# A change to a kernel

A Trainium2 kernel in raw Bass. Each change is traced through the code before it is run; then its result is given, and at the end why.

## The inputs

From the reference program:

~~~python
D_MODEL = 1024
BATCH = 1
SEQ = 256
DEPTH = 2
N_META = 16
EXPAND = 2
D_INNER = EXPAND * D_MODEL
BLOCK = 128
ROPE_THETA = 10000.0
EPS = 1e-6
NEG_INF = -1e30
MLA_HEADS = 8
MLA_Q_RANK = 384
MLA_KV_RANK = 256
MLA_NOPE = 128
MLA_ROPE = 64
MLA_QK = MLA_NOPE + MLA_ROPE
MLA_V = 128
MLA_WIDTH = MLA_HEADS * MLA_V
SWA_HEADS = 8
SWA_KV_HEADS = 2
SWA_REP = SWA_HEADS // SWA_KV_HEADS
SWA_HEAD_DIM = 128
SWA_WINDOW = 128
SWA_WIDTH = SWA_HEADS * SWA_HEAD_DIM
SWA_KV_WIDTH = SWA_KV_HEADS * SWA_HEAD_DIM
LRU_WIDTH = D_INNER
LRU_BLOCKS = 16
LRU_BLOCK_DIM = LRU_WIDTH // LRU_BLOCKS
LRU_C = 8.0
CONV_WIDTH = 4
CONV_PAD_LEFT = 2
CONV_PAD_RIGHT = 1
EVEN_SPLITS = (MLA_Q_RANK, MLA_KV_RANK, MLA_ROPE, SWA_WIDTH, SWA_KV_WIDTH, SWA_KV_WIDTH, D_INNER)
EVEN_IN = MLA_Q_RANK + MLA_KV_RANK + MLA_ROPE + SWA_WIDTH + 2 * SWA_KV_WIDTH + D_INNER
ODD_SPLITS = (LRU_WIDTH, D_INNER)
ODD_IN = LRU_WIDTH + D_INNER
N_EVEN = (DEPTH + 1) // 2
N_ODD = DEPTH // 2
CHUNK = 64
def setup_inputs(seed=0):
    out = dict(first_inputs(seed))
    for name, value in second_inputs(seed + 1).items():
        if name != "x":
            out[name + "_2"] = value
    return out
def setup_inputs(seed=0):
    import zlib
    import numpy as np
    out = dict(_drawn_inputs(seed))
    spreads = {}
    factors = {'norm_g': 7.154,
     'mla_g_q_lat': 8.0,
     'mla_g_kv_lat': 8.0,
     'mla_g_qn': 8.0,
     'mla_g_kn': 8.0,
     'swa_g_qn': 8.0,
     'swa_g_kn': 8.0,
     'swa_sink': 8.0,
     'lru_b_a': 64.0,
     'lru_b_x': 62.419,
     'lb_logits_2': 200.0,
     'hgrn_norm_2': 200.0,
     'lru_conv_b': 8.0,
     'ffn1_norm_2': 8.0,
     'ffn1_w_gate_2': 7.73,
     'ffn1_w_up_2': 7.203,
     'ffn1_w_down_2': 7.214,
     'mix_norm_2': 36.601,
     'pool_w_2': 5.001,
     'pool_scale_2': 51.553,
     'w_pool_proj_2': 4.983,
     'ffn2_norm_2': 8.0,
     'ffn2_w_gate_2': 7.696,
     'ffn2_w_up_2': 7.245,
     'ffn2_w_down_2': 7.247,
     'w_hgrn_proj_2': 3.05}
    for name, (base, spread) in spreads.items():
        noise = np.random.default_rng([zlib.crc32(name.encode()), seed]).standard_normal(out[name].shape)
        drawn = base * np.exp(spread * noise) if base else spread * noise
        out[name] = jnp.asarray(drawn.astype(out[name].dtype))
    for name, factor in factors.items():
        out[name] = (out[name] * factor).astype(out[name].dtype)
    return out
~~~

## The kernel

This version passes the check below. Parts that the changes do not touch are left out, as marked.

~~~python
from contextlib import ExitStack, contextmanager
import numpy as np
import concourse.bass as bass
from concourse import mybir
F32 = mybir.dt.float32
F32R = mybir.dt.float32r
U32 = mybir.dt.uint32
ALU = mybir.AluOpType
ACT = mybir.ActivationFunctionType
AX_X = mybir.AxisListType.X
P = 128
D = 1024
DC = D // P
# ... lines 14 to 16 left out
T2 = SEQ
EPS = 1e-6
LAYERS = 2
NEVER = -1e30
RING = 6
RAW = 3
LEAD = 4
# ... lines 24 to 26 left out
FFN_SLABS = 3 * FF
HEADS = 4
HD = HEADS * T2
LEVELS = (1, 2, 4, 8, 16, 32, 64, 128)
M_F, M_I, M_Q, M_U, M_OG, M_G, M_PW, M_MIX = 0, 4, 8, 12, 16, 20, 32, 37
MIX_SLABS = M_MIX + 2 * DC
LAYER_SLABS = 2 * FFN_SLABS + MIX_SLABS + 1
POOL_PAD = 16
MIX_TILES = 28
# ... lines 36 to 54 left out
C2 = 211
C_F1, C_MX, C_F2, C_PS, C_HN, C_LAYER = 0, 8, 16, 24, 28, 32
# ... lines 57 to 59 left out
    def at(self, k):
        return Slab(self.turn + (self.slot + k) // RING, (self.slot + k) % RING)
# ... lines 62 to 64 left out
class Count:
    def __init__(self, eng, sem):
        self.eng, self.sem, self.base, self.k = eng, sem, 0, 0
    def up(self, ins):
        ins.then_inc(self.sem, 1)
        self.k += 1
    def wait(self):
        self.eng.wait_ge(self.sem, self.base + self.k)
    def step(self, ins):
        self.up(ins)
        self.wait()
    @contextmanager
    def loop(self, i, trips, per):
        start = self.base + self.k
        self.base, self.k = start + i * per, 0
        yield
        assert self.k == per, f"{self.k} in a turn, not {per}"
        self.base, self.k = start + trips * per, 0
def f32(ap):
    return ap.bitcast(F32)
def program(nc, stream, x0, cols, rope, mats, band, levels, inv_count, out):
    slabs = stream.shape[0]
    ncols = cols.shape[1]
    with ExitStack() as ctx:
        def sb(name, shape, dt=F32):
            return ctx.enter_context(nc.sbuf_tensor(name, shape, dt))
        def sem(name):
            return ctx.enter_context(nc.semaphore(name))
        PS = ctx.enter_context(nc.psum_tensor("PS", [P, 8, 512], F32))
# ... lines 94 to 97 left out
        zf = sb("zf", [P, DC, T1])
        YH = sb("YH", [P, 16, T1], F32R)
        YL = sb("YL", [P, 16, T1], F32R)
# ... lines 101 to 107 left out
        C = sb("C", [P, ncols])
        ones = sb("ones", [P, P])
        warm = sb("warm", [P, 2])
        lb = sb("lb", [P, 12, LAYERS, HEADS])
        sp = sb("sp", [P, 4, 32])
# ... lines 113 to 120 stand in the diff
        taken = [0]
        def part(*dims):
            n = int(np.prod(dims))
            ap = work[:, taken[0]:taken[0] + n]
            taken[0] += n
            assert taken[0] <= work.shape[1], taken[0]
            if len(dims) == 2:
                return ap.rearrange("p (a b) -> p a b", a=dims[0])
            if len(dims) == 3:
                return ap.rearrange("p (a b c) -> p a b c", a=dims[0], b=dims[1])
            return ap
# ... lines 132 to 145 left out
        SB = [zflat[:, b * 3 * (T1 + 1):(b + 1) * 3 * (T1 + 1)].rearrange("p (a k) -> p a k", a=3) for b in range(2)]
# ... lines 147 to 150 left out
        XC = part(2, 4, T1)
        LA, LW, LI = part(2, 8, T1), part(2, 8, T1), part(2, 8, T1)
        GR, GS = part(2, 4, T2), part(4, T2)
        ptmp = part(T1)
        HS = zf[:, 0:2, :]
# ... lines 156 to 162 stand in the diff
        og = part(HD)
        gt = part(16, T2)
        u, wa, wb = (part(4, POOL_PAD + T2) for _ in range(3))
        rsb, rsc = part(T2), part(2)
        nH, nL = YH[:, DC:2 * DC, :], YL[:, DC:2 * DC, :]
        dH, dL = YH[:, 0:4, 0:T2], YL[:, 0:4, 0:T2]
        pH, pL = YH[:, 4:8, 0:T2], YL[:, 4:8, 0:T2]
        M = fz
        landed = [sem(f"landed{i}") for i in range(RAW)]
        hi_ready, lo_ready, w_used = sem("hi_ready"), sem("lo_ready"), sem("w_used")
        x_loaded, p_loaded, c_loaded, x_ready = sem("x_loaded"), sem("p_loaded"), sem("c_loaded"), sem("x_ready")
        consts, warm_ready = sem("consts"), sem("warm_ready")
# ... lines 175 to 179 left out
        dve_step, act_step, pool_step = sem("dve_step"), sem("act_step"), sem("pool_step")
        lb_d, lb_a = sem("lb_d"), sem("lb_a")
        tile_out, v_out = sem("tile_out"), sem("v_out")
# ... lines 183 to 191 left out
        sp_d, sp_a = sem("sp_d"), sem("sp_a")
        xcd_ready, xcp_ready, xhi_ready, xlo_ready, pre_done = sem("xcd_ready"), sem("xcp_ready"), sem("xhi_ready"), sem("xlo_ready"), sem("pre_done")
# ... lines 194 to 204 stand in the diff
        sums_ready = sem("sums_ready")
        xhi_done, xlo_done, xsq_ready, xss_ready = sem("xhi_done"), sem("xlo_done"), sem("xsq_ready"), sem("xss_ready")
# ... lines 207 to 214 left out
        def layer_slab(lay, k):
            return Slab(lay * LAYER_TURNS + TURN2, SLOT2).at(k)
        K_FFN = (0, FFN_SLABS + MIX_SLABS)
# ... lines 218 to 248 left out
        def _(sp):
            sp.dma_start(X[:], x0).then_inc(x_loaded, 16)
            sp.dma_start(ident[:], mats[:, 2, :]).then_inc(p_loaded, 16)
            sp.dma_start(C[:], cols).then_inc(p_loaded, 16)
# ... lines 253 to 261 left out
            for c in range(DC):
                sp.wait_ge(out_ready, c + 1)
                sp.dma_start(out[:, c, :], zf[:, c, 0:T2]).then_inc(stored, 16)
            sp.wait_ge(stored, 16 * DC)
        @block.gpsimd
        def _(pool):
            step = Count(pool, pool_step)
            pool.memset(ones[:], 1.0).then_inc(consts, 1)
            pool.memset(warm[:], 1.0).then_inc(warm_ready, 1)
# ... lines 271 to 278 stand in the diff
            step.step(pool.memset(U[:], 0.0))
# ... lines 280 to 296 left out
            def low_in(g, r):
                n, a = 4 * g + r, r % 2
                pool.wait_ge(xhi_ready, n + 1)
                pool.tensor_tensor(hL[:, a, :], XC[:, g % 2, r, :], f32(hH[:, a, :]), ALU.subtract).then_inc(xlo_ready, 1)
# ... lines 301 to 321 left out
            step.up(pool.memset(wa[:], 0.0))
            step.step(pool.memset(wb[:], 0.0))
            pool.memset(u[:], 0.0).then_inc(u2_clear, 1)
# ... lines 325 to 331 stand in the diff
                step.step(pool.tensor_tensor(wa[:, 2:4, B0:], wb[:, 2:4, B0:], wb[:, 2:4, B0 - 4:-4], ALU.add))
                step.step(pool.tensor_tensor(wb[:, 3, B0:], wa[:, 3, B0:], wa[:, 3, B0 - 8:-8], ALU.add))
                for g in range(4):
                    w = (wa, wb)[g % 2]
                    step.up(pool.tensor_tensor(w[:, g, B0:], w[:, g, B0:], inv[:, g, :], ALU.mult))
                step.wait()
                for g in range(4):
                    w = (wa, wb)[g % 2]
                    last = pool.tensor_tensor(wa[:, g, B0:], w[:, g, B0:], u[:, g, B0:], ALU.subtract)
                last.then_inc(d_ready, 1)
        def tree(buf, m):
            v = buf[:, :].rearrange("p (b two m) -> p b two m", two=2, m=m)
# ... lines 344 to 349 stand in the diff
            else:
                eng.wait_ge(xcp_ready, 2 * g + r - 1)
        @block.scalar
        def _(act):
            step = Count(act, act_step)
            def split(s):
                act.wait_ge(landed[s.slot % RAW], (s.turn * (RING // RAW) + s.slot // RAW + 1) * 16)
                if not (isinstance(s.turn, int) and s.turn == 0):
                    act.wait_ge(w_used, s.n - RING + 1)
                act.activation(w_hi[:, s.slot, :], raw[:, s.slot % RAW, :], ACT.Copy).then_inc(hi_ready, 1)
            def norm(v, xr, T, xo):
                for c in range(DC):
                    if xr is not None:
                        act.wait_ge(x_ready, xr + c // 2 + 1)
                    act.activation(zf[:, c, 0:T], X[:, c, xo:xo + T], ACT.Square).then_inc(sq_ready, 1)
# ... lines 365 to 371 left out
            def norm_hi(v, T):
                for c in range(DC):
                    act.wait_ge(zf_ready, v * DC + c + 1)
                    act.activation(zH[:, c, 0:T], zf[:, c, 0:T], ACT.Copy).then_inc(zhi_ready, 1)
            def enter(xr, col, last=False):
                def square(j):
                    act.wait_ge(x_ready, xr + j + 1)
                    act.activation(zf[:, 2 * j:2 * j + 2, 0:T2], X[:, 2 * j:2 * j + 2, XO:], ACT.Square).then_inc(xsq_ready, 1)
                def high(c):
                    act.wait_ge(x_ready, xr + c // 2 + 1)
                    act.activation(zH[:, c, 0:T2], X[:, c, XO:], ACT.Copy, scale=C[:, bass.ds(col + c, 1)]).then_inc(xhi_done, 1)
                for j in range(4):
                    if j == 3 or last:
                        square(j)
                    if not last:
                        high(2 * j)
                        high(2 * j + 1)
                    if j < 3 and not last:
                        square(j)
# ... lines 391 to 397 left out
            def ffn(base, f0, e):
                def turn(g, f, b, d):
# ... lines 400 to 404 left out
                    act.activation(sg[:, b, :], sg[:, b, :], ACT.Silu).then_inc(sg_ready, 1)
# ... lines 406 to 408 left out
                    act.activation(hH[:, b, 0:T2], hf[:, b, :], ACT.Copy).then_inc(hhi_ready, 1)
# ... lines 410 to 416 left out
            def mixer(lay, e):
                base = layer_slab(lay, K_MIX)
# ... lines 419 to 486 stand in the diff
                    for k in range(2):
                        later(M_OG + 2 * j + k)
                    if j == 5:
# ... lines 490 to 515 stand in the diff
                        split(base.at(mix_o(m - 1) + LEAD))
                    act.wait_ge(mf_ready, lay * DC + m + 1)
                    act.activation(hH[:, m % 2, 0:T2], hf[:, m % 2, :], ACT.Copy).then_inc(mhi_ready, 1)
                split(base.at(mix_o(DC - 1) + LEAD))
            def job(s, jobs, at=None):
                split(s.at(LEAD))
                act.wait_ge(w_used, s.n + 1)
                for j, dst, rows, width in jobs:
                    act.activation(dst, PS[0:rows, 4 + j % 4, 0:width], ACT.Copy).then_inc(job_out, 1)
# ... lines 525 to 549 left out
            def even_layer():
# ... lines 551 to 587 left out
                def exps(n):
                    b, kind = n % 2, n // NH
                    if kind == 0 and n >= 2:
                        act.wait_ge(t_done, n - 1)
                    for t, (_, m) in enumerate(ROWS):
                        act.wait_ge(nb_ready, 3 * n + t + 1)
                        src = PS[0:m, t, 0:T1] if kind == 0 else SB[b][0:m, t, :]
                        dst = SB[b][0:m, t, 0:T1] if kind == 0 else SB[b][0:m, t, :]
                        act.activation(dst, src, ACT.Exp, bias=stat[0:m, b, 1, t:t + 1], scale=qscale[0:m, n, t:t + 1] if kind == 0 else 1.0,
                                       accum_out=stat[0:m, b, 2, t:t + 1]).then_inc(e_done, 1)
# ... lines 598 to 625 left out
            def odd_layer():
# ... lines 627 to 637 left out
                def gates(g, r, s):
# ... lines 639 to 641 left out
                    for q in range(4):
# ... lines 643 to 648 left out
                        bias = (C_BX if q % 2 else C_BA) + 16 * d + n
                        dst = (LI if q % 2 else LW)[:, g % 2, 2 * r + d, :]
# ... lines 651 to 668 left out
                for g in range(GROUPS):
                    for p in range(2):
                        for a in range(2):
# ... lines 672 to 674 left out
                            act.wait_ge(w_used, s.n + 1)
                            if g:
                                act.wait_ge(gp_ready, 4 * (g - 1) + r + 1)
                            act.activation(GS[:, r, :], PS[:, 4 + j_gate(g, r) % 4, 0:T2], ACT.Sigmoid).then_inc(job_out, 1)
# ... lines 679 to 710 left out
            even_layer()
# ... lines 712 to 718 stand in the diff
                mixer(lay, lay * 3 + 1)
                enter(lay * 12 + XR2 + 4, lay * C_LAYER + C2 + C_F2)
                ffn(layer_slab(lay, K_FFN[1]), lay * 2 * FF + FF, lay * 3 + 2)
                split(layer_slab(lay, LAYER_SLABS - 1 + LEAD))
            enter(LAYERS * 12 + XR2 - 4, None, last=True)
            root(LAYERS * 3)
        @block.vector
        def _(dve):
            step = Count(dve, dve_step)
            def split(s):
                dve.wait_ge(hi_ready, highs(s))
                dve.tensor_tensor(w_lo[:, s.slot, :], raw[:, s.slot % RAW, :], f32(w_hi[:, s.slot, :]),
                                  ALU.subtract).then_inc(lo_ready, 1)
            def split_both(s):
                dve.wait_ge(landed[s.slot % RAW], (s.turn * (RING // RAW) + s.slot // RAW + 1) * 16)
                dve.wait_ge(w_used, s.n - RING + 1)
                step.step(dve.tensor_copy(w_hi[:, s.slot, :], raw[:, s.slot % RAW, :]))
                dve.tensor_tensor(w_lo[:, s.slot, :], raw[:, s.slot % RAW, :], f32(w_hi[:, s.slot, :]),
                                  ALU.subtract).then_inc(lo_ready, 1)
            def norm(v, xr, T, xo, col):
                dve.wait_ge(ssq_ready, v + 1)
                w, n = tiles(T)
                dve.tensor_scalar(rs[0:w, 0:n], PS[0:w, 6, 0:n], 1.0 / D, EPS, ALU.mult, ALU.add).then_inc(ms_ready, 1)
# ... lines 742 to 749 left out
                def low(c):
                    dve.wait_ge(zhi_ready, v * DC + c + 1)
                    dve.tensor_tensor(zL[:, c, 0:T], zf[:, c, 0:T], f32(zH[:, c, 0:T]), ALU.subtract).then_inc(zlo_ready, 1)
# ... lines 753 to 774 left out
            def enter(e, n, s, scale, col):
                def low(c):
                    dve.wait_ge(xhi_done, e * DC + c + 1)
                    dve.scalar_tensor_tensor(zL[:, c, 0:T2], X[:, c, XO:], C[:, bass.ds(col + c, 1)], f32(zH[:, c, 0:T2]),
                                             ALU.mult, ALU.subtract).then_inc(xlo_done, 1)
                residual(n, s, scale, 0)
                residual(n, s, scale, 1)
                low(0)
                low(1)
                residual(n, s, scale, 2)
                low(2)
                low(3)
                residual(n, s, scale, 3)
                low(4)
                low(5)
                fold(e)
                low(6)
                low(7)
# ... lines 793 to 798 left out
            def ffn(base, f0, e):
                def turn(g, f, b, d):
# ... lines 801 to 804 left out
                    dve.wait_ge(w_used, g.n + 1)
                    dve.tensor_tensor(sg[:, b, :], PS[:, 4 + b, 0:T2], rsb, ALU.mult).then_inc(ga_ready, 1)
                    dve.wait_ge(w_used, g.n + 2)
# ... lines 808 to 814 left out
                    dve.tensor_tensor(hL[:, b, 0:T2], hf[:, b, :], f32(hH[:, b, 0:T2]), ALU.subtract).then_inc(hlo_ready, 1)
                for f in range(2):
                    turn(base.at(ffn_g(f)), f0 + f, f, f > 0)
                with dve.Fori(0, FF // 2 - 1) as i:
                    for b in range(2):
# ... lines 820 to 827 stand in the diff
                    dve.scalar_tensor_tensor(zf[:, c, 0:T2], X[:, c, XO:], C[:, bass.ds(col + c, 1)], rsb,
                                             ALU.mult, ALU.mult).then_inc(zf_ready, 1)
                def low(c):
                    v = (lay + 2) * DC + c + 1
                    dve.wait_ge(zhi_ready, v)
                    dve.tensor_tensor(nL[:, c, 0:T2], zf[:, c, 0:T2], f32(nH[:, c, 0:T2]), ALU.subtract).then_inc(zlo_ready, 1)
# ... lines 834 to 836 left out
                for h in range(4):
                    dve.wait_ge(w_used, base.at(h).n + 1)
                    dve.tensor_tensor(heads(fz, h), PS[:, 4 + h, 0:T2], rsb, ALU.mult).then_inc(f_out, 1)
# ... lines 840 to 851 left out
                dve.wait_ge(fsig_ready, lay + 1)
                dve.scalar_tensor_tensor(Lg[:], fz[:], 0.0, Lg[:], ALU.min, ALU.subtract).then_inc(logsig_ready, 1)
                dve.wait_ge(logsig_ready, lay + 1)
                split(base.at(6 + LEAD))
                for h in range(4):
# ... lines 857 to 883 stand in the diff
                        factors(j, m)
# ... lines 885 to 893 left out
                    if j < 7:
                        dve.wait_ge(ps_ready, lay * 8 + j + 1)
                        sl, _ = tree(Sf, m)
# ... lines 897 to 899 left out
                        dve.tensor_tensor(pr, pr, pl[:, :, m - 1:m].to_broadcast([P, B, m]), ALU.add).then_inc(ps_ready, 1)
                    split(base.at(M_OG + 2 * j + 1 + LEAD))
                    if j == 6:
                        dve.wait_ge(dhi_ready, lay + 1)
                        dve.tensor_tensor(dL[:], wa[:, :, POOL_PAD:], f32(dH[:]), ALU.subtract).then_inc(dlo_ready, 1)
# ... lines 905 to 946 stand in the diff
                split(base.at(mix_o(DC - 1) + LEAD))
            lam = C[:, C_LAM:C_LAM + 32]
            def first_parts():
# ... lines 950 to 953 left out
                dve.tensor_tensor(lb[:, 0, 1], LB[:, 1], lb[:, 11, 0], ALU.subtract).then_inc(lb_d, 1)
            def middle_parts():
# ... lines 956 to 978 left out
                dve.tensor_scalar(lb[:, 6], lb[:, 9], 1e-18, None, ALU.max).then_inc(lb_d, 1)
# ... lines 980 to 986 left out
            def even_layer():
# ... lines 988 to 1029 left out
                def finish(i):
# ... lines 1031 to 1039 left out
                    else:
                        if kind not in KEYS:
                            step.wait()
# ... lines 1043 to 1048 left out
                            step.step(dve.tensor_tensor(ROT[:, b], ROT[:, b], XG[:, b], ALU.add))
                            last = dve.tensor_tensor(KS[:], ROT[:, b], UR, ALU.mult)
# ... lines 1051 to 1057 stand in the diff
                        unit(i)
                    if 0 < i <= len(UNITS):
# ... lines 1060 to 1062 left out
                dve.tensor_scalar(qscale[:, NH:], qscale[:, NH:], 1.0 / 128, EPS, ALU.mult, ALU.add).then_inc(qms_ready, 1)
# ... lines 1064 to 1204 left out
            for k in range(FIRST, LEAD):
                split(Slab(0, k))
# ... lines 1207 to 1218 stand in the diff
                residual(LAYERS * 3 + 1, layer_slab(LAYERS, -1), 0.5, j)
            fold(LAYERS * 3)
            root(LAYERS * 3)
# ... lines 1222 to 1226 left out
        def _(pe):
            def mm3(to, s, k, xh, xl, start, stop):
                wh, wl = w_hi[:, s.slot, k * P:(k + 1) * P], w_lo[:, s.slot, k * P:(k + 1) * P]
                pe.matmul(to, wh, xh, start=start, stop=False, skip_group_check=True)
                pe.matmul(to, wh, xl, start=False, stop=False, skip_group_check=True)
                return pe.matmul(to, wl, xh, start=False, stop=stop, skip_group_check=True)
# ... lines 1233 to 1247 left out
            def from_z(s, to, v=None, T=T2, xo=0):
# ... lines 1249 to 1253 left out
                last.then_inc(w_used, 1)
# ... lines 1255 to 1441 left out
            def enter(base, e, banks, columns=False):
                slabs = [base.at(i) for i in range(4)]
                def chunk(i, k):
                    return mm3(PS[:, banks[i], 0:T2], slabs[i], k, zH[:, k, 0:T2], zL[:, k, 0:T2], k == 0, k == DC - 1)
                pe.wait_ge(lo_ready, slabs[3].n + 1)
                for k in range(EARLY):
                    pe.wait_ge(xlo_done, e * DC + k + 1)
                    for i in range(4):
                        chunk(i, k)
                pe.wait_ge(xss_ready, e + 1)
                if columns:
                    for t in range(2):
                        pe.matmul(PS[:, 1, t:t + 1], zf[:, 0, t * P:(t + 1) * P], ones[:, 0:1], start=True, stop=True)
                pe.matmul(PS[:, 0, 0:T2], ones[:], zf[:, 0, 0:T2], start=True, stop=True).then_inc(xss_done, 1)
                for i in range(4):
                    for k in range(EARLY, DC):
                        if i == 0:
                            pe.wait_ge(xlo_done, e * DC + k + 1)
                        last = chunk(i, k)
                    last.then_inc(w_used, 1)
# ... lines 1462 to 1479 left out
            def mixer(lay, e):
# ... lines 1481 to 1495 stand in the diff
                    s = base.at(M_I + q)
# ... lines 1497 to 1505 left out
                    last.then_inc(w_used, 1)
                def pairs(a, b):
                    for h in range(HEADS):
                        for t in range(2):
                            n = h * T2 + t * P
                            last = pe.matmul(PS[:, h // 2, (h % 2) * T2 + t * P:(h % 2) * T2 + (t + 1) * P],
                                             a[:, n:n + P], b[:, n:n + P], start=True, stop=True, skip_group_check=True)
# ... lines 1513 to 1519 stand in the diff
                        n = M_OG + 2 * j + k
                        project(n, n - M_Q)
# ... lines 1522 to 1528 stand in the diff
                            last = pe.matmul(PS[:, 2, h * P:(h + 1) * P], M[:, n:n + P], M[:, n + P:n + 2 * P],
                                             start=True, stop=True, skip_group_check=True)
                        last.then_inc(lv_done, 1)
# ... lines 1532 to 1538 stand in the diff
                project(M_G + 12, M_G + 12 - M_Q)
                pe.wait_ge(a_ready, lay * 9 + 9)
                pe.wait_ge(v_out, lay + 1)
# ... lines 1542 to 1547 left out
                last.then_inc(o_done, 1)
                project(M_G + 13, M_G + 13 - M_Q)
                pe.wait_ge(osq_ready, lay + 1)
                for n in range(8):
                    last = pe.matmul(PS[:, 0, n:n + 1], Lg[:, n * P:(n + 1) * P], ones[:, 0:1], start=True, stop=True)
                last.then_inc(oss_done, 1)
# ... lines 1554 to 1559 left out
                pe.wait_ge(plo_ready, lay + 1)
                for m in range(DC + 1):
                    b = m % 2
                    if m < DC:
                        s = base.at(mix_p(m))
                        pe.wait_ge(lo_ready, s.n + 1)
                        if m == 0:
                            pe.wait_ge(tile_out, lay * MIX_TILES + MIX_TILES)
                        if m >= 2:
                            pe.wait_ge(mf_ready, lay * DC + m - 1)
                        for k in range(DC):
                            if m == 0 and k == 4:
                                pe.wait_ge(glo_ready, lay + 1)
                            xh, xl = (pH, pL) if k < 4 else (dH, dL)
                            last = mm3(PS[:, 4 + b, (k // 4) * T2:(k // 4 + 1) * T2], s, k, xh[:, k % 4, :], xl[:, k % 4, :],
                                       k % 4 == 0, k % 4 == 3)
                        last.then_inc(w_used, 1)
# ... lines 1577 to 1589 stand in the diff
                s = layer_slab(lay, LAYER_SLABS - 1)
                pe.wait_ge(lo_ready, s.n + 1)
                pe.matmul(PS[:, 7, 0:P], ones[:], ones[:], start=True, stop=True).then_inc(w_used, 1)
            pe.wait_ge(xss_ready, LAYERS * 3 + 1)
            pe.matmul(PS[:, 0, 0:T2], ones[:], zf[:, 0, 0:T2], start=True, stop=True).then_inc(xss_done, 1)
# ... lines 1595 to 1674 left out
def _constants():
# ... lines 1676 to 1690 left out
    bias = np.where(seen, 0.0, NEVER).astype(np.float32)
# ... lines 1692 to 1723 left out
~~~

## The check

Each version is built for the chip and then run in the instruction-level simulator with its race detector on. The run must end, and the outputs must be finite and agree with the reference within bounds. A version can fail by a data race, a semaphore race, a deadlock, NaN or inf, wrong values, a read of memory that it has not written, or a refusal by the build. The simulator fills memory that was never written with NaN and refuses most reads of bytes that still belong to an earlier tile.

## Change 1, to the kernel above

~~~diff
--- before.py
+++ after.py
@@ -113,8 +113,8 @@
         rms = sb("rms", [P, 8])
         qscale = sb("qscale", [P, 2 * NH, 3])
         gain = sb("gain", [P, 1])
-        fixed = sb("fixed", [P, 3])
-        eps_col, step_cols = fixed[:, 0:1], fixed[:, 1:3]
+        fixed = sb("fixed", [P, 1])
+        eps_col = fixed[:, 0:1]
         stat = sb("stat", [P, 2, 3, 3])
         sg, hf = zf[:, 0:2, 0:T2], zf[:, 2:4, 0:T2]
         work = sb("work", [P, 22464])
@@ -156,7 +156,7 @@
         taken[0] = 0
         lv = part(8, P)
         inv = part(4, T2)
-        fz, qz, Ee, Lg, Mx, Kt, Qt, Pf, Sf = (part(HD) for _ in range(9))
+        fz, Ee, Lg, Mx, Kt, Qt, Pf, Sf = (part(HD) for _ in range(8))
         Aa = part(2 * HEADS, P)
         Ab = Sf[:, 0:HEADS * P].rearrange("p (h s) -> p h s", s=P)
         V = Mx[:, :].rearrange("p (t n) -> p t n", t=2)
@@ -194,11 +194,10 @@
         tau_ready, la_ready, sw_ready, li_ready, gp_ready = sem("tau_ready"), sem("la_ready"), sem("sw_ready"), sem("li_ready"), sem("gp_ready")
         lws_ready, ls_ready, oylo_ready = sem("lws_ready"), sem("ls_ready"), sem("oylo_ready")
         fsig_ready, logsig_ready, mixf_ready = sem("fsig_ready"), sem("logsig_ready"), sem("mixf_ready")
-        kq_ready, ksig_ready, qsig_ready, ps_ready, ex_ready = sem("kq_ready"), sem("ksig_ready"), sem("qsig_ready"), sem("ps_ready"), sem("ex_ready")
+        ksig_ready, ps_ready, ex_ready = sem("ksig_ready"), sem("ps_ready"), sem("ex_ready")
         m_ready, lv_done, a_ready = sem("m_ready"), sem("lv_done"), sem("a_ready")
         d_ready, dhi_ready, dlo_ready = sem("d_ready"), sem("dhi_ready"), sem("dlo_ready")
-        pf_ready, phi_ready, plo_ready = sem("pf_ready"), sem("phi_ready"), sem("plo_ready")
-        gsig_ready, ogsig_ready = sem("gsig_ready"), sem("ogsig_ready")
+        phi_ready, plo_ready = sem("phi_ready"), sem("plo_ready")
         o_done, osq_ready, oss_done, odiag_ready, ospread_done, oms_ready, oroot_ready = sem("o_done"), sem("osq_ready"), sem("oss_done"), sem("odiag_ready"), sem("ospread_done"), sem("oms_ready"), sem("oroot_ready")
         hg_ready, ghi_ready, glo_ready = sem("hg_ready"), sem("ghi_ready"), sem("glo_ready")
         mf_ready, mhi_ready, mlo_ready = sem("mf_ready"), sem("mhi_ready"), sem("mlo_ready")
@@ -271,8 +270,6 @@
             pool.memset(stat[:], 0.0).then_inc(consts, 1)
             pool.memset(qscale[:], 1.0).then_inc(consts, 1)
             pool.memset(fixed[:, 0:1], EPS).then_inc(consts, 1)
-            pool.memset(fixed[:, 1:2], 1.0).then_inc(consts, 1)
-            pool.memset(fixed[:, 2:3], 0.5).then_inc(consts, 1)
             pool.wait_ge(uout_ready, len(UNITS))
             pool.dma_start(MASK, band).then_inc(m_loaded, 16)
             pool.wait_ge(x_ready, 4)
@@ -325,7 +322,7 @@
             pool.wait_ge(u2_clear, 1)
             pool.wait_ge(c2_loaded, 32)
             B0 = POOL_PAD
-            with pool.Fori(0, LAYERS) as lay, step.loop(lay, LAYERS, 8):
+            for lay in range(LAYERS):
                 pool.wait_ge(tile_out, lay * MIX_TILES + 8)
                 step.step(pool.tensor_tensor(wa[:, :, B0:], u[:, :, B0:], u[:, :, B0 - 1:-1], ALU.add))
                 step.step(pool.tensor_tensor(wb[:, 1:4, B0:], wa[:, 1:4, B0:], wa[:, 1:4, B0 - 2:-2], ALU.add))
@@ -344,6 +341,10 @@
             return v[:, :, 0, :], v[:, :, 1, :]
         def tiles(T):
             return (96, 3) if T == T1 else (P, T // P)
+        def heads(buf, h):
+            return buf[:, h * T2:(h + 1) * T2]
+        def mix_bank(j):
+            return 4 + (j % 4 if j < 24 else j % 2)
         def conv_done(eng, g, r):
             if r < 2:
                 eng.wait_ge(xcd_ready, 2 * g + r + 1)
@@ -419,68 +420,69 @@
                 def normed(c):
                     act.wait_ge(zf_ready, (lay + 2) * DC + c + 1)
                     act.activation(nH[:, c, 0:T2], zf[:, c, 0:T2], ACT.Copy).then_inc(zhi_ready, 1)
-                def take(k, j, dst):
+                def tile(k):
                     k += k >= M_PW
                     split(base.at(k + LEAD))
                     act.wait_ge(w_used, base.at(k).n + 1)
-                    act.activation(dst, PS[:, 4 + j % 2, 0:T2], ACT.Copy).then_inc(tile_out, 1)
+                def later(k):
+                    j = k - M_Q
+                    tile(k)
+                    at = PS[:, mix_bank(j), 0:T2]
+                    if k < M_U:
+                        last = act.activation(heads(Qt, k - M_Q), at, ACT.Silu)
+                    elif k < M_OG:
+                        last = act.activation(u[:, k - M_U, POOL_PAD:], at, ACT.Copy)
+                    elif k < M_G:
+                        h = k - M_OG
+                        hn = lay * C_LAYER + C2 + C_HN + h
+                        act.activation(heads(og, h), at, ACT.Copy, scale=C[:, hn:hn + 1])
+                        last = act.activation(heads(Ee, h), at, ACT.Tanh, scale=0.5)
+                    else:
+                        last = act.activation(gt[:, k - M_G, :], at, ACT.Tanh, scale=0.5)
+                    last.then_inc(tile_out, 1)
                 split(base.at(LEAD))
                 root(e, True)
+                act.preload_act_table_set("natural_log_exp_and_others")
                 for k in range(1, 4):
                     split(base.at(k + LEAD))
                 act.wait_ge(f_out, lay * 4 + 4)
                 step.step(act.activation(Ee[:], fz[:], ACT.Abs))
                 split(base.at(M_I + LEAD))
                 step.step(act.activation(Ee[:], Ee[:], ACT.Exp, scale=-1.0))
+                act.activation(Lg[:], Ee[:], ACT.Ln, bias=1.0).then_inc(fsig_ready, 1)
                 for c in range(4):
                     normed(c)
-                for c in range(4, 6):
-                    normed(c)
                 split(base.at(M_I + 1 + LEAD))
-                act.activation(Lg[:], Ee[:], ACT.Ln, bias=1.0).then_inc(fsig_ready, 1)
-                for c in range(6, DC):
+                for c in range(4, DC):
                     normed(c)
                 split(base.at(M_I + 2 + LEAD))
                 act.wait_ge(logsig_ready, lay + 1)
                 for h in range(4):
-                    sl = slice(h * T2, (h + 1) * T2)
-                    step.up(act.activation(Pf[:, sl], Lg[:, sl], ACT.Abs, bias=lb[:, 10, lay, h:h + 1]))
+                    step.up(act.activation(heads(Pf, h), heads(Lg, h), ACT.Abs, bias=lb[:, 10, lay, h:h + 1]))
                 step.wait()
                 step.step(act.activation(Pf[:], Pf[:], ACT.Exp, scale=-1.0))
                 split(base.at(M_I + 3 + LEAD))
                 act.activation(Pf[:], Pf[:], ACT.Ln, bias=1.0).then_inc(mixf_ready, 1)
-                for h in range(4):
-                    take(M_Q + h, h, qz[:, h * T2:(h + 1) * T2])
-                act.activation(Kt[:], fz[:], ACT.Sigmoid, scale=-1.0).then_inc(ksig_ready, 1)
-                act.wait_ge(tile_out, lay * MIX_TILES + 4)
-                act.activation(og[:], qz[:], ACT.Sigmoid).then_inc(qsig_ready, 1)
-                def later(k):
-                    if k < M_OG:
-                        take(k, k - M_Q, u[:, k - M_U, POOL_PAD:])
-                    elif k < M_G:
-                        act.wait_ge(kq_ready, lay + 1)
-                        take(k, k - M_Q, og[:, (k - M_OG) * T2:(k - M_OG + 1) * T2])
-                    else:
-                        take(k, k - M_Q, gt[:, k - M_G, :])
+                for k in range(M_Q, M_U):
+                    later(k)
                 def exps(j, m):
                     act.wait_ge(ps_ready, lay * 8 + j + 1)
+                    ml, mr = tree(M, m)
                     if j:
                         act.wait_ge(lv_done, lay * 9 + j + 1)
-                    ml, mr = tree(M, m)
-                    act.activation(ml, tree(Sf, m)[0], ACT.Exp).then_inc(ex_ready, 1)
+                        act.activation(ml, tree(Sf, m)[0], ACT.Exp).then_inc(ex_ready, 1)
                     act.activation(mr, tree(Pf, m)[1], ACT.Exp).then_inc(ex_ready, 1)
                 act.wait_ge(u2_clear, 1)
                 later(M_U)
                 act.wait_ge(ps_ready, lay * 8 + 1)
+                act.activation(Kt[:], Sf[:], ACT.Exp).then_inc(ksig_ready, 1)
+                exps(0, 1)
+                for k in range(M_U + 1, M_OG):
+                    later(k)
                 act.wait_ge(w_used, base.at(M_I + 3).n + 1)
                 for t in range(2):
                     last = act.activation(V[:, t, :], PS[:, 2 + t, :], ACT.Copy, scale=rsc[:, t:t + 1])
                 last.then_inc(v_out, 1)
-                later(M_U + 1)
-                act.wait_ge(ksig_ready, lay + 1)
-                exps(0, 1)
-                for k in range(M_U + 2, M_OG):
-                    later(k)
                 for j, m in enumerate(LEVELS):
                     if j:
                         exps(j, m)
@@ -490,26 +492,23 @@
                         act.wait_ge(d_ready, lay + 1)
                         act.activation(dH[:], wa[:, :, POOL_PAD:], ACT.Copy).then_inc(dhi_ready, 1)
                 split(base.at(M_PW + LEAD))
+                act.wait_ge(w_used, base.at(M_PW).n + 1)
+                for g in range(4):
+                    ps = lay * C_LAYER + C2 + C_PS + g
+                    last = act.activation(pH[:, g, :], PS[:, 6 + g // 2, (g % 2) * T2:(g % 2 + 1) * T2], ACT.Copy,
+                                          scale=C[:, ps:ps + 1])
+                last.then_inc(phi_ready, 1)
                 later(M_G + 12)
-                act.wait_ge(pf_ready, lay * 4 + 4)
-                act.activation(pH, zf[:, 0:4, 0:T2], ACT.Copy).then_inc(phi_ready, 1)
                 act.wait_ge(o_done, lay + 1)
                 act.activation(Lg[:], PS[:, 2:4, :], ACT.Square).then_inc(osq_ready, 1)
                 later(M_G + 13)
                 act.activation(warm[:, 1:2], warm[:, 0:1], ACT.Sqrt)
                 act.wait_ge(oms_ready, lay + 1)
                 act.activation(rms[:], rms[:], ACT.Sqrt).then_inc(oroot_ready, 1)
-                act.wait_ge(tile_out, lay * MIX_TILES + 24)
-                act.activation(Ee[:], og[:], ACT.Sigmoid).then_inc(ogsig_ready, 1)
                 later(M_G + 14)
-                for c in (0, 2):
-                    act.activation(gt[:, 4 * c:4 * c + 4, :], gt[:, 4 * c:4 * c + 4, :], ACT.Sigmoid).then_inc(gsig_ready, 1)
                 later(M_G + 15)
-                act.wait_ge(hg_ready, lay * 4 + 4)
+                act.wait_ge(hg_ready, lay + 1)
                 act.activation(dH, zf[:, 4:8, 0:T2], ACT.Copy).then_inc(ghi_ready, 1)
-                act.wait_ge(tile_out, lay * MIX_TILES + MIX_TILES)
-                for c in (1, 3):
-                    act.activation(gt[:, 4 * c:4 * c + 4, :], gt[:, 4 * c:4 * c + 4, :], ACT.Sigmoid).then_inc(gsig_ready, 1)
                 for m in range(DC):
                     split(base.at(mix_p(m) + LEAD))
                     if m:
@@ -712,7 +711,7 @@
             norm(1, 0, T1, 0)
             norm_hi(1, T1)
             odd_layer()
-            with act.Fori(0, LAYERS) as lay, step.loop(lay, LAYERS, 7):
+            for lay in range(LAYERS):
                 enter(lay * 12 + XR2 - 4, lay * C_LAYER + C2 + C_F1)
                 ffn(layer_slab(lay, K_FFN[0]), lay * 2 * FF, lay * 3)
                 enter(lay * 12 + XR2, lay * C_LAYER + C2 + C_MX)
@@ -820,8 +819,6 @@
                         g = base.at(ffn_g(2 + b))
                         turn(Slab(g.turn + i, g.slot), f0 + i * 2 + 2 + b, b, True)
                 split(base.at(FFN_SLABS - 1 + LEAD))
-            def heads(buf, h):
-                return buf[:, h * T2:(h + 1) * T2]
             def mixer(lay, e, col):
                 base = layer_slab(lay, K_MIX)
                 def normed(c):
@@ -857,27 +854,23 @@
                     step.up(dve.tensor_scalar(heads(Mx, h), heads(Lg, h), lb[:, 8, lay, h:h + 1], lb[:, 7, lay, h:h + 1],
                                               ALU.add, ALU.max))
                 split(base.at(7 + LEAD))
-                step.up(dve.memset(Sf[:], 0.0))
+                for h in range(4):
+                    step.up(dve.scalar_tensor_tensor(heads(Sf, h), heads(Lg, h), lb[:, 8, lay, h:h + 1], heads(fz, h),
+                                                     ALU.add, ALU.subtract))
                 step.wait()
                 dve.wait_ge(mixf_ready, lay + 1)
                 dve.tensor_tensor(Pf[:], Pf[:], Mx[:], ALU.add).then_inc(ps_ready, 1)
                 for k in range(8, 12):
                     split(base.at(k + LEAD))
-                dve.wait_ge(ksig_ready, lay + 1)
-                for h in range(4):
-                    step.up(dve.tensor_scalar(heads(Kt, h), heads(Kt, h), lb[:, 9, lay, h:h + 1], None, ALU.mult))
-                step.wait()
-                dve.wait_ge(qsig_ready, lay + 1)
-                dve.tensor_tensor(Qt[:], qz[:], og[:], ALU.mult).then_inc(kq_ready, 1)
-                dve.wait_ge(kq_ready, lay + 1)
                 psA = PS[:, 0:2, :].rearrange("p b (c s) -> p (b c) s", s=P)
                 def factors(j, m):
-                    dve.wait_ge(ex_ready, lay * 16 + 2 * j + 2)
-                    ml, mr = tree(M, m)
-                    step.up(dve.tensor_tensor(ml, ml, tree(Kt, m)[0], ALU.mult))
+                    dve.wait_ge(ex_ready, lay * 15 + 2 * j + 1)
+                    mr = tree(M, m)[1]
                     dve.tensor_tensor(mr, mr, tree(Qt, m)[1], ALU.mult).then_inc(m_ready, 1)
+                split(base.at(M_U + LEAD))
+                dve.wait_ge(tile_out, lay * MIX_TILES + 4)
                 factors(0, 1)
-                for k in range(M_U, M_OG):
+                for k in range(M_U + 1, M_OG):
                     split(base.at(k + LEAD))
                 for j, m in enumerate(LEVELS):
                     if j:
@@ -905,42 +898,42 @@
                 dve.wait_ge(lv_done, lay * 9 + 9)
                 dve.tensor_copy(Ab[:], PS[:, 2, :].rearrange("p (h s) -> p h s", s=P)).then_inc(a_ready, 1)
                 split(base.at(M_PW + LEAD))
+                dve.wait_ge(tile_out, lay * MIX_TILES + 12)
+                step.up(dve.scalar_tensor_tensor(og[:], Ee[:], 1.0, og[:], ALU.add, ALU.mult))
                 split(base.at(M_PW + 1 + LEAD))
-                dve.wait_ge(w_used, base.at(M_PW).n + 1)
+                dve.wait_ge(phi_ready, lay + 1)
                 for g in range(4):
-                    dve.tensor_scalar(zf[:, g, 0:T2], PS[:, 6 + g // 2, (g % 2) * T2:(g % 2 + 1) * T2],
-                                      C[:, bass.ds(lay * C_LAYER + C2 + C_PS + g, 1)], None, ALU.mult).then_inc(pf_ready, 1)
-                dve.wait_ge(phi_ready, lay + 1)
-                dve.tensor_tensor(pL, zf[:, 0:4, 0:T2], f32(pH), ALU.subtract).then_inc(plo_ready, 1)
+                    ps = lay * C_LAYER + C2 + C_PS + g
+                    last = dve.scalar_tensor_tensor(pL[:, g, :], PS[:, 6 + g // 2, (g % 2) * T2:(g % 2 + 1) * T2], C[:, ps:ps + 1],
+                                                    f32(pH[:, g, :]), ALU.mult, ALU.subtract)
+                last.then_inc(plo_ready, 1)
+                step.wait()
+                dve.wait_ge(o_done, lay + 1)
+                step.up(dve.tensor_tensor(og[:], og[:], PS[:, 2:4, :].rearrange("p b t -> p (b t)"), ALU.mult))
+                dve.wait_ge(oss_done, lay + 1)
+                dve.tensor_scalar(rms[:], PS[:, 0, 0:8], 4.0 / P, 4.0 * EPS, ALU.mult, ALU.add).then_inc(oms_ready, 1)
                 split(base.at(M_PW + 2 + LEAD))
-                dve.wait_ge(oss_done, lay + 1)
-                dve.tensor_scalar(rms[:], PS[:, 0, 0:8], 1.0 / P, EPS, ALU.mult, ALU.add).then_inc(oms_ready, 1)
                 dve.wait_ge(oroot_ready, lay + 1)
                 step.step(dve.reciprocal(rms[:], rms[:]))
                 dve.tensor_tensor(Lg[:, :].rearrange("p (n t) -> p n t", t=P), ident[:, None, :].to_broadcast([P, 8, P]),
                                   rms[:, :, None].to_broadcast([P, 8, P]), ALU.mult).then_inc(odiag_ready, 1)
-                step.step(dve.tensor_copy(Mx[:], PS[:, 2:4, :].rearrange("p b t -> p (b t)")))
-                dve.wait_ge(ogsig_ready, lay + 1)
-                step.up(dve.tensor_tensor(og[:], og[:], Ee[:], ALU.mult))
                 split(base.at(M_PW + 3 + LEAD))
                 dve.wait_ge(ospread_done, lay + 1)
-                step.step(dve.tensor_tensor(Mx[:], Mx[:], PS[:, 0:2, :].rearrange("p b t -> p (b t)"), ALU.mult))
-                for h in range(4):
-                    dve.scalar_tensor_tensor(zf[:, 4 + h, 0:T2], heads(Mx, h), C[:, bass.ds(lay * C_LAYER + C2 + C_HN + h, 1)],
-                                             heads(og, h), ALU.mult, ALU.mult).then_inc(hg_ready, 1)
+                dve.tensor_tensor(zf[:, 4:8, 0:T2], og[:, :].rearrange("p (h t) -> p h t", h=4),
+                                  PS[:, 0:2, :].rearrange("p b (h t) -> p (b h) t", h=2), ALU.mult).then_inc(hg_ready, 1)
                 dve.wait_ge(ghi_ready, lay + 1)
                 dve.tensor_tensor(dL, zf[:, 4:8, 0:T2], f32(dH), ALU.subtract).then_inc(glo_ready, 1)
                 split(base.at(M_PW + 4 + LEAD))
                 for m in range(DC):
                     b = m % 2
-                    if m % 4 == 0:
-                        dve.wait_ge(gsig_ready, lay * 4 + m // 2 + 2)
+                    if m == 0:
+                        dve.wait_ge(tile_out, lay * MIX_TILES + MIX_TILES)
                     split(base.at(mix_p(m) + LEAD))
                     if m:
                         split(base.at(mix_o(m - 1) + LEAD))
                     dve.wait_ge(w_used, base.at(mix_p(m)).n + 1)
-                    step.step(dve.tensor_tensor(gt[:, m::DC, :], PS[:, 4 + b, :].rearrange("p (c t) -> p c t", c=2),
-                                                gt[:, m::DC, :], ALU.mult))
+                    step.step(dve.scalar_tensor_tensor(gt[:, m::DC, :], gt[:, m::DC, :], 1.0,
+                                                       PS[:, 4 + b, :].rearrange("p (c t) -> p c t", c=2), ALU.add, ALU.mult))
                     dve.tensor_tensor(hf[:, b, :], gt[:, m, :], gt[:, DC + m, :], ALU.add).then_inc(mf_ready, 1)
                     dve.wait_ge(mhi_ready, lay * DC + m + 1)
                     dve.tensor_tensor(hL[:, b, 0:T2], hf[:, b, :], f32(hH[:, b, 0:T2]), ALU.subtract).then_inc(mlo_ready, 1)
@@ -1051,7 +1044,7 @@
                     last.then_inc(uout_ready, 1)
                 step.up(dve.tensor_tensor(gain[:], C[:, C_QN:C_QN + 1], C[:, C_KN:C_KN + 1], ALU.mult))
                 dve.wait_ge(c_loaded, 16 * 3)
-                dve.wait_ge(consts, 6)
+                dve.wait_ge(consts, 4)
                 for i in range(16):
                     split(even(E_G + i + LEAD))
                     if i < len(UNITS):
@@ -1207,12 +1200,12 @@
             even_layer()
             norm(1, 0, T1, 0, C_N1)
             odd_layer()
-            with dve.Fori(0, LAYERS) as lay, step.loop(lay, LAYERS, 45):
-                enter(lay * 3, lay * 3 + 1, layer_slab(lay, -1), step_cols[:, bass.ds(lay, 1)], lay * C_LAYER + C2 + C_F1)
+            for lay in range(LAYERS):
+                enter(lay * 3, lay * 3 + 1, layer_slab(lay, -1), 0.5 if lay else 1.0, lay * C_LAYER + C2 + C_F1)
                 ffn(layer_slab(lay, K_FFN[0]), lay * 2 * FF, lay * 3)
                 enter(lay * 3 + 1, lay * 3 + 2, layer_slab(lay, FFN_SLABS - 1), 0.5, lay * C_LAYER + C2 + C_MX)
                 mixer(lay, lay * 3 + 1, lay * C_LAYER + C2 + C_MX)
-                enter(lay * 3 + 2, lay * 3 + 3, layer_slab(lay, K_FFN[1] - 1), 1.0, lay * C_LAYER + C2 + C_F2)
+                enter(lay * 3 + 2, lay * 3 + 3, layer_slab(lay, K_FFN[1] - 1), 0.5, lay * C_LAYER + C2 + C_F2)
                 ffn(layer_slab(lay, K_FFN[1]), lay * 2 * FF + FF, lay * 3 + 2)
                 split(layer_slab(lay, LAYER_SLABS - 1 + LEAD))
             for j in range(4):
@@ -1481,15 +1474,17 @@
                 base = layer_slab(lay, K_MIX)
                 def project(k, j, first=False):
                     s = base.at(k + (k >= M_PW))
-                    if j >= 2:
+                    if j >= 24:
                         pe.wait_ge(tile_out, lay * MIX_TILES + j - 1)
+                    elif j >= 4:
+                        pe.wait_ge(tile_out, lay * MIX_TILES + j - 3)
                     else:
                         pe.wait_ge(f_out, lay * 4 + j + 1)
                     pe.wait_ge(lo_ready, s.n + 1)
                     for c in range(DC):
                         if first:
                             pe.wait_ge(zlo_ready, (lay + 2) * DC + c + 1)
-                        last = mm3(PS[:, 4 + j % 2, 0:T2], s, c, nH[:, c, 0:T2], nL[:, c, 0:T2], c == 0, c == DC - 1)
+                        last = mm3(PS[:, mix_bank(j), 0:T2], s, c, nH[:, c, 0:T2], nL[:, c, 0:T2], c == 0, c == DC - 1)
                     last.then_inc(w_used, 1)
                 enter(base, e, (4, 5, 6, 7), True)
                 for q in range(4):
@@ -1513,7 +1508,8 @@
                     last.then_inc(lv_done, 1)
                 for k in range(M_Q, M_OG):
                     project(k, k - M_Q, k == M_Q)
-                pe.wait_ge(kq_ready, lay + 1)
+                pe.wait_ge(ksig_ready, lay + 1)
+                pe.wait_ge(tile_out, lay * MIX_TILES + 4)
                 pairs(Kt, Qt)
                 for j, m in enumerate(LEVELS):
                     for k in range(2):
@@ -1522,7 +1518,7 @@
                     pe.wait_ge(m_ready, lay * 8 + j + 1)
                     pe.wait_ge(a_ready, lay * 9 + j + 1)
                     if m < P:
-                        pairs(M, M)
+                        pairs(M if j else Kt, M)
                     else:
                         for h in range(HEADS):
                             n = h * T2
@@ -1532,7 +1528,7 @@
                 s = base.at(M_PW)
                 pe.wait_ge(lo_ready, s.n + 1)
                 pe.wait_ge(dlo_ready, lay + 1)
-                pe.wait_ge(v_out, lay + 1)
+                pe.wait_ge(tile_out, lay * MIX_TILES + 24)
                 for g in range(4):
                     last = mm3(PS[:, 6 + g // 2, (g % 2) * T2:(g % 2 + 1) * T2], s, g, dH[:, g, :], dL[:, g, :], True, True)
                 last.then_inc(w_used, 1)
@@ -1577,13 +1573,13 @@
                     if m:
                         pe.wait_ge(mlo_ready, lay * DC + m)
                         down(base.at(mix_o(m - 1)), *half(1 - b), m == 1, m == DC)
-            pe.wait_ge(consts, 6)
+            pe.wait_ge(consts, 4)
             norm(0, T1)
             even_layer()
             pe.wait_ge(x_ready, 4)
             norm(1, T1)
             odd_layer()
-            with pe.Fori(0, LAYERS) as lay:
+            for lay in range(LAYERS):
                 ffn(layer_slab(lay, K_FFN[0]), lay * 2 * FF, lay * 3)
                 mixer(lay, lay * 3 + 1)
                 ffn(layer_slab(lay, K_FFN[1]), lay * 2 * FF + FF, lay * 3 + 2)
~~~

### Trace

1. The hunks in order:
- `fixed` shrinks to one column and `step_cols` goes.
- `qz` leaves `work`.
- Semaphores `kq_ready`, `qsig_ready`, `pf_ready`, `gsig_ready` and `ogsig_ready` go.
- Two pool memsets go, and `consts` waits drop from 6 to 4.
- The layer loops on Pool, ACT, DVE and PE become Python loops.
- `heads` moves out, and `mix_bank` is new (banks 4-7).
- ACT mixer: Silu goes into `Qt`, Tanh into `Ee` and `gt`, `Kt = Exp(Sf)`, `pH` comes from PSUM, and level 0 drops its left exp.
- DVE mixer: `Sf` seeding, `factors`, `og`, `pL`, `rms` and `gt` change.
- Residual scale becomes 0.5.
- PE: `project` waits and banks change, as do the level 0 operand and the M_PW wait.

2. `consts`. The printed increments are ones, stat, qscale and `fixed[:, 0:1]`, four in all. Both printed waits ask for 4. `step_cols` held 1.0 and 0.5, and `0.5 if lay else 1.0` gives the same values.

3. Static loops. `Count` without `loop` goes on adding to `k`, so `wait` asks for the running total. The two per-turn asserts left with the loops. The FFN loop still forms `g.turn + i` with an int on the left, the form `start + i * per` already has. This closes.

4. `work` layout. Do the shifted pool memsets hit a live odd-layer buffer? `u` moves from 17408 to 16384, `wa` to 17472 and `wb` to 18560, ending at 19648 instead of 20672. The odd-layer offsets and the pool waits before line 321 are partly left out. If the 1100 columns of `U` come first and T1 = 272, GR is 16332-18380, GS ends at 19404 and ptmp at 19676. The old trio covered the same three buffers. The extra GR part is its first half, used by older groups. Nothing printed fails.

5. PE banks. Projection j uses bank 4+j%4 up to j=23 and bank 4+j%2 from j=24.
- j=0..3 wait `f_out` 1..4, which frees that very bank.
- j=4 waits `tile_out` 1, so tile 0 has left bank 4.
- j=23 waits 20, so tile 19 has left bank 7.
- M_PW writes banks 6 and 7 after `tile_out` 24, so tiles 22 and 23 are out.
- j=24 (bank 4) waits 23, and tile 20 is out. j=25 (bank 5) waits 24, and tile 21 is out. j=26 waits 25, and j=27 waits 26.
- ACT reads the bank given by the same `mix_bank(j)`.

The mix phase waits 28 and `plo_ready`, so the M_PW readers are done. No PE collision follows.

6. The removed `v_out` wait. V is read from banks 2 and 3. At level 7 PE writes bank 2, after j=23 waited for tile 19. ACT copies V before tile 8, and the Trainium skill ("PSUM — Partial Sum Buffer") makes the ScalarE queue strict FIFO. The later `v_out` wait stays.

7. `ex_ready`. Level 0 gives 1, and levels 1 to 7 give 2 each, so 15 per layer. `factors` waits 2j+1: 1, 3, ..., 15, in layer 1 from 16 to 30. Each value covers both exps of its level. `Kt` precedes the level 0 exp on ACT, so the DVE update of `Sf` follows its read. `exps(0)` overwrites `fz`; DVE reads `fz` into `Sf` and runs `step.wait()` before `ps_ready`.

8. Level 0 operand. `pairs(Kt, M)` reads all of M, whose left halves still hold `fz`. The bytes are written and finite, and the right-half increments order them. The masking lines are left out, but level 0 wants left keys against right queries, which `Kt` and `mr` supply.

9. Mathematics. `Lg` is log sigmoid(f), so `Lg + lb8 - fz` is log sigmoid(-f) plus lb8. The use of lb8 beside `lb7` in the max fits log(1-lb). Hence `exp(Sf)` is k, and later left exps carry k with the decay, so dropping the left multiply is consistent. (1+tanh(x/2))·x·hn is 2·silu·hn. `4.0 / P, 4.0 * EPS` gives a root twice as large, so the reciprocal cancels the 2. The gates are 2·sigmoid, and residual scale 0.5 replaces 1.0 on exactly the enter after the mixer. Values hold.

10. Same-engine reads on DVE. `og` is updated under `step.up` and `step.wait()` follows. The second `og` update is `up`, and `step.step(dve.reciprocal(...))` waits for it before the final product. `Ee` and `og` come from ACT under `tile_out` 12. Each new DVE instruction has at most one PSUM tensor. `p b (h t) -> p (b h) t` merges a 512 step with 256, so it is one uniform step of 256.

11. Deadlock around the moved splits. DVE now splits slabs 12-15, then 16, before `tile_out` 4. ACT makes tiles 0-3 with slabs 12-15, splits 16 in `later(M_U)` and waits for slab 12's projection, which needs only tile 0 out and lo 12. Then it waits `ps_ready`, already issued by DVE. `exps(0)` needs nothing more, so `factors(0)` proceeds and slabs 17-19 follow. At the tail, ACT splits 36, gives `phi_ready`, then splits 37. DVE splits 37 before waiting `phi_ready`, and PE's j=24 needs neither `plo_ready` nor 37. `oss_done` needs `osq_ready`, which follows tile 24. `hg_ready` now counts 1 per layer, against `lay + 1`. No cycle appears.

12. Banks 2 and 3 after `o_done`. ACT runs `act.wait_ge(o_done, lay + 1)` then Square on `PS[:, 2:4, :]`; DVE runs the same wait, then `og[:] * PS[:, 2:4, :]`. Does anything order them? None of DVE's earlier waits, `phi_ready` and `tile_out` 12 among them, follows the Square, and ACT waits on nothing from DVE there. Formerly the DVE copy stood behind `oroot_ready`, after Square. So two unordered reads meet in the same banks. The Trainium skill ("PSUM — Partial Sum Buffer") says that even ScalarE-read with VectorE-read on one bank and quadrant raises a collision on silicon. Both are reads, so no byte depends on their order. Whether the simulator's detector counts two reads is not settled by the printed lines.

13. Remaining operands. Copy with a column scale already appears in `enter`. `preload_act_table_set` is a new call, and its set has exp and ln; printed lines do not show its definition. ACT reads banks 6 and 7 for `pH` and DVE reads them after `phi_ready`, so that pair is ordered.

14. Weighing. Counts, banks, values and splits agree. The riskiest new access is the DVE read of `PS[:, 2:4, :]`. PE's writes are closed to it by `o_done`, but ACT's Square is not. It changes no value and is a conflict only if two reads count as one. The forecast leans to a pass, with a data race over banks 2 and 3 as the main alternative.

Verdict before the run: it passes the check (chance of passing: 64 in 100).

### Result

The version failed with a data race.

~~~text
PsumBankConflict: PSUM bank conflict (core 0): Activation READ(PS) and the earlier DVE READ(PS) both use PSUM bank 2, partitions 0-31, and nothing orders them: the earlier instruction is DVE instruction #1007 and engine Activation is only synchronized with DVE instructions through #999.
Prior Instruction I-4444 : DVE TensorTensor wait:S[o_done]>=1 out=[dt.float32@work_set+11264:[[22464, 128], [1, 1024]]] in=[dt.float32@work_set+11264:[[22464, 128], [1, 1024]], dt.float32@PS_set+1024:[[4096, 128], [1, 1024]]] op=AluOpType.mult  update:S[dve_step]++1
Current Instruction I-1876 : ACT Activation wait:S[o_done]>=1 out=[dt.float32@work_set+4096:[[22464, 128], [1, 1024]]] in=[dt.float32@PS_set+1024:[[4096, 128], [1, 1024]], 0, 1, 0] func=ActivationFunctionType.Square  update:S[osq_ready]++1
~~~

## Trying a fix

Step 12 found this fault: DVE #1007, the `og` product, and ACT's Square both read bank 2 after only `o_done` >= 1, and Activation knows DVE only through #999. The product has to wait for Square's `osq_ready`, which already precedes the following `oss_done` wait.

~~~diff
--- before.py
+++ after.py
@@ -910,4 +910,5 @@
                 step.wait()
                 dve.wait_ge(o_done, lay + 1)
+                dve.wait_ge(osq_ready, lay + 1)
                 step.up(dve.tensor_tensor(og[:], og[:], PS[:, 2:4, :].rearrange("p b t -> p (b t)"), ALU.mult))
                 dve.wait_ge(oss_done, lay + 1)
~~~

`osq_ready` rises once per layer when Square completes, so both banks are free of ACT before DVE reads them. No increment is added. Square needs nothing that DVE issues after this wait, and the next DVE wait, `oss_done`, already depends on it through PE, so no new cycle arises. The layer 1 increment follows the counted one on ACT. The remaining risk is a second fault in left-out lines or in the values, hidden by this early stop. Chance of passing: 80 in 100.

The patched version passed the check.

The run confirms that the wait on `osq_ready` orders the two reads, that no deadlock follows, and that no second fault was hidden; the patched version was not run on a chip. The patch cures the fault. The only overlap given up is the one that collided. The `o_done` wait kept in front is now redundant, since the square itself waits for it. No other place needs mending.

## Why change 1 failed

The deciding rule is in the message and on the Trainium skill's PSUM page: two engines on one bank and quadrant collide, read against read included.

In the passing kernel the DVE `tensor_copy` of `PS[:, 2:4, :]` stood after the waits on `oss_done` and `oroot_ready`, both of which follow the square.

A chip is exposed too: the page measured error 1004 and mostly wrong data for colliding reads. This kernel was not run on one.

The trace in hindsight. Step 12 found the right pair and quoted the right page, then dropped it: "Both are reads, so no byte depends on their order." The same page refutes that, since colliding readers mostly get wrong data. The step left open whether the simulator's detector counts two reads; the page's rule, with reads against reads included, was reason to expect that it does. Step 14 then repeated "a conflict only if two reads count as one" and chose a pass.

The printed code was enough. Between the `pH` copies and the square ACT does only `later(M_G + 12)` and the wait on `o_done`, and neither needs the DVE multiply. Before the multiply, DVE waits on nothing that follows the square.

Step 3 miscounts, without effect on the verdict: three per-turn asserts left with the loops, since Pool, ACT and DVE each used `step.loop` (8, 7 and 45) and only PE did not. Step 4 also misplaces the extra part of `GR`, again without effect on the verdict: with its own offsets the first half of `GR` ends at 17356, so the newly covered columns 16384 to 17408 take in the first 52 columns of the second half too. The other counts hold on recount: `ex_ready` at 15 per layer, four `consts`, and the `work` offsets of `u`, `wa` and `wb`. The patched version passed with one wait added, so the rest of the change holds under the check.

To carry over. When a change moves a PSUM read by VectorE or ScalarE earlier, list every other engine's access to that bank and quadrant, whichever semaphore releases it, and treat read against read as a conflict unless a chain of waits orders the two.
